# A change to a kernel

A Trainium2 kernel in Tile for eight cores. Each change is traced through the code before it is run; then its result is given, and at the end why.

## The inputs

From the reference program:

~~~python
D_MODEL = 1024
BATCH = 1
SEQ = 256
DEPTH = 2
PLE_DIM = 256
FOX_HEADS = 8
FOX_HEAD_DIM = 64
FOX_WIDTH = FOX_HEADS * FOX_HEAD_DIM
Q_BLOCK = 128
POOL_WINDOWS = (2, 4, 8, 16)
POOL_GROUPS = 4
POOL_GROUP_DIM = 128
POOL_WIDTH = POOL_GROUPS * POOL_GROUP_DIM
GDN_HEADS = 4
GDN_HEAD_DIM = 128
GDN_WIDTH = GDN_HEADS * GDN_HEAD_DIM
GDN_CONV = 4
GDN_CHUNK = 64
N_BRANCHES = 3
IN_SPLITS = (3 * FOX_WIDTH, FOX_HEADS, POOL_WIDTH, 3 * GDN_WIDTH, GDN_HEADS, GDN_HEADS, GDN_WIDTH, N_BRANCHES * D_MODEL)
IN_WIDTH = sum(IN_SPLITS)
PEER_HEADS = 8
PEER_KEYS = 128
PEER_N_EXPERTS = PEER_KEYS * PEER_KEYS
PEER_QUERY_DIM = 256
PEER_HALF = PEER_QUERY_DIM // 2
PEER_TOPK = 16
PEER_TOKEN_BLOCK = 128
DEEPNORM_ALPHA = (2 * DEPTH) ** 0.25
DEEPNORM_BETA = (8 * DEPTH) ** -0.25
LN_EPS = 1e-5
RMS_EPS = 1e-6
L2_EPS = 1e-6
kernel_name = "hybrid_fox_pool_gdn_peer_deepnorm"
~~~

The reference program's inputs, by name, type and shape, before any split over the cores:

~~~text
x: bfloat16 [1, 256, 1024]
p: bfloat16 [2, 1, 256, 256]
w_in: bfloat16 [2, 1024, 7184]
fox_fb: bfloat16 [2, 8]
pool_w: bfloat16 [2, 4, 128, 128]
pool_scale: bfloat16 [2, 512]
gdn_conv: bfloat16 [2, 4, 1, 1536]
gdn_a_log: bfloat16 [2, 4]
gdn_dt_bias: bfloat16 [2, 4]
gdn_norm: bfloat16 [2, 128]
w_branch: bfloat16 [2, 3, 512, 1024]
w_out: bfloat16 [2, 1024, 1024]
ln1_g: bfloat16 [2, 1024]
ln1_b: bfloat16 [2, 1024]
peer_wq: bfloat16 [2, 1024, 2048]
peer_k1: bfloat16 [2, 8, 128, 128]
peer_k2: bfloat16 [2, 8, 128, 128]
peer_u: bfloat16 [2, 16384, 1024]
peer_v: bfloat16 [2, 16384, 1024]
ple_gate: bfloat16 [2, 1024, 1024]
ple_proj: bfloat16 [2, 256, 1024]
ln2_g: bfloat16 [2, 1024]
ln2_b: bfloat16 [2, 1024]
~~~

## The kernel

This version passes the check below. Parts that the changes do not touch are left out, as marked.

~~~python
from contextlib import ExitStack
import ml_dtypes
import numpy as np
import concourse.bass as bass
from concourse import mybir
BF = mybir.dt.bfloat16
F32 = mybir.dt.float32
U32 = mybir.dt.uint32
A = mybir.AluOpType
AF = mybir.ActivationFunctionType
AXX = mybir.AxisListType.X
ALL = ("core_a", "core_b", "hbm")
PAIR = ("core_a", "core_b")
GROUPS = [list(range(8))]
NL = 2
ALPHA = 4 ** 0.25
NEG = -1e30
def input_shard_spec():
    return {
        "fox_fb": (None, ALL),
        "pool_w": (None, PAIR, None, "hbm"),
        "pool_scale": (None, ALL),
# ... lines 23 to 50 left out
        same = (p // (2 * b)) == (f // (2 * b))
# ... lines 52 to 57 left out
        src, dst = t[:, None], t[None, :]
# ... lines 59 to 66 left out
def kernel(tc, ins, outs):
    nc = tc.nc
    V, S, G, T, SP = nc.vector, nc.scalar, nc.gpsimd, nc.tensor, nc.sync
# ... lines 70 to 74 left out
    with ExitStack() as es:
        cst = es.enter_context(tc.sbuf_pool(name="cst", bufs=1))
        wp = es.enter_context(tc.sbuf_pool(name="wp", bufs=1))
# ... lines 78 to 86 left out
        def sb(shape, dt, name, pool=None, **k):
            return (pool or ap_).tile(shape, dt, name=name, tag=k.pop("tag", name), **k)
        def ps(shape, dt=F32, tag="p"):
            return psum[tag].tile(shape, dt, name="ps_" + tag, tag=tag)
        def exchange(dst, src, **pat):
            with tc.collective(replica_groups=GROUPS, shared_outs=[dst], sems=1) as cc:
                (recv,) = cc.sems
                inc = cc.remote_dma_broadcast_einops(dst, src, remote_sem=recv, **pat)
                cc.wait_inc(recv, inc, acquire=[dst])
        bulk = []
        gate = []
        def load(dst, src, pace=4):
            ins_ = SP.dma_start(out=dst, in_=src)
            ins_ = getattr(ins_, "ins", ins_)
            info = mybir.DependencyInfo(mybir.DependencyClass.Sync, mybir.DependencyReason.DATA)
            if gate:
                tc.add_manual_dep(ins_, gate[-1].name, info, reason="start of a bulk load")
            if len(bulk) >= pace:
                tc.add_manual_dep(ins_, bulk[-pace].name, info, reason="pace of bulk loads")
            bulk.append(ins_)
# ... lines 107 to 109 left out
        def preload(func):
            S.activation(junk[:], zero1[:], func)
        def warm(n):
            p = ps([128, 512], tag="t")
            for _ in range(n):
                T.matmul(p[:], lhsT=wz[:, 0:128], rhs=wz[:], start=True, stop=True)
        AG = dict(repeat="R p f -> S p R f")
# ... lines 117 to 123 left out
        S.dma_start(out=mats[:, 0:4, :], in_=mats_d[:, 0:4, :])
# ... lines 125 to 128 left out
        prowb = sb([12, 128], BF, "prowb", cst)
        G.memset(prowb[:], 0.0)
        w_in = ins["w_in"]
        def load_w_in(l):
            def cols(dst, c0, n):
                load(dst, w_in[l, :, bass.ds(c0, n)].rearrange("(k p) c -> p k c", p=128), 2 if l else 6)
            wfba = sb([128, 8, 3], BF, f"wfba{l}", wp)
# ... lines 136 to 143 left out
            if l == 0:
                cv = ins["gdn_conv"]
                def cvrow(dst, c0, n):
                    SP.dma_start(out=dst, in_=cv[:, :, 0, bass.ds(c0, n)].rearrange("l j c -> (l j) c"))
                cvrow(prow[0:8, :], h * 128 + 512, 128)
                cvrow(prow[8:16, :], h * 128, 128)
                cvrow(prow[16:24, 0:64], pid * 64 + 1024, 64)
                cvrow(prow[16:24, 64:128], h * 128 - (pid % 2) * 64 + 1088, 64)
                for i, n in enumerate(("fox_fb", "gdn_a_log", "gdn_dt_bias")):
                    S.dma_start(out=prs[:, i, :], in_=ins[n][:, 0:1].rearrange("l o -> o l").partition_broadcast(128))
            cols(wg[:, :, 128:256], h * 128 + 2056, 128)
            cols(wg[:, :, 256:320], pid * 64 + 3080, 64)
            cols(wg[:, :, 320:384], h * 256 - pid * 64 + 3144, 64)
            if l == 0:
                S.dma_start(out=mats[:, 4:11, :], in_=mats_d[:, 4:11, :])
            for i in range(3):
                cols(wf[:, :, i * 64 : i * 64 + 64], pid * 64 + 512 * i, 64)
            cols(wg[:, :, 384:448], pid * 64 + 3600, 64)
            cols(wpl[:], h * 128 + 1544, 128)
            for i in range(3):
                cols(wgt[:, :, i * 128 : i * 128 + 128], pid * 128 + 4112 + 1024 * i, 128)
            return wfba, wg, wf, wpl, wgt
        w0 = load_w_in(0)
        xo = sb([128, 2, 128], BF, "xo")
        SP.dma_start(out=xo[:], in_=ins["x"][0, :, bass.ds(pid * 128, 128)].rearrange("(b p) c -> p b c", p=128))
        band = sb([128, 2, 256], BF, "band", cst)
        SP.dma_start(out=band[:], in_=band_d[bass.ds((pid // 2) * 256, 256), :].rearrange("(b p) c -> p b c", p=128))
        icnt = sb([128, 256], F32, "icnt", cst)
        SP.dma_start(out=icnt[64:128, :], in_=icnt_d[bass.ds((pid // 2) * 64, 64), :])
        lnr = sb([128, NL, 4, 128], BF, "lnr", tag="e2")
        for i, n in enumerate(("ln1_g", "ln1_b", "ln2_g", "ln2_b")):
            SP.dma_start(out=prowb[2 * i : 2 * i + 2, :], in_=ins[n][:, :])
        SP.dma_start(out=prowb[8:10, 0:64], in_=ins["gdn_norm"][:, :])
        SP.dma_start(out=prowb[10:12, 64:128], in_=ins["pool_scale"][:, :])
        for i, n in enumerate(("ln1_g", "ln1_b", "ln2_g", "ln2_b")):
            SP.dma_start(out=lnr[:, :, i, :], in_=ins[n][:, :].partition_broadcast(128))
        onesb = sb([128, 1], BF, "onesb", cst)
        V.memset(onesb[:], 1.0)
        ones = sb([128, 128], BF, "ones", cst)
        V.memset(ones[:], 1.0)
        wz = sb([128, 512], BF, "wz", cst)
        V.memset(wz[:], 0.0)
        identf = sb([128, 128], F32, "identf", cst)
        V.tensor_copy(identf[:], ident)
        nhalf = sb([128, 2], F32, "nhalf", cst)
        G.memset(nhalf[:], -0.5)
# ... lines 190 to 209 left out
        def make_diag(l, eng):
            dg = sb([128, 12, 128], BF, "dg")
            eng.tensor_tensor(
                dg[:].rearrange("p (c j) f -> p c j f", c=3),
                ident.unsqueeze(1).unsqueeze(1).to_broadcast([128, 3, 4, 128]),
                prm[:].rearrange("p (c l j) -> p l c j", c=3, l=2)[:, l].unsqueeze(3).to_broadcast([128, 3, 4, 128]),
                op=A.mult,
            )
            return dg
# ... lines 219 to 221 left out
        G.iota(iorep[:], [[1, 128], [0, 16]], base=0, channel_multiplier=0, allow_small_or_imprecise_dtypes=True)
        lnf = sb([128, NL, 4, 128], F32, "lnf", cst)
        prmb = sb([128, 12], F32, "prmb", cst)
        zn = sb([128, NL], F32, "zn", cst)
        def late_setup():
            pprm = ps([128, 12], BF, "t")
            T.transpose(pprm[:], prowb[:], ident[0:12, 0:12])
            V.tensor_copy(prmb[:], pprm[:])
            V.tensor_scalar(zn[:], prmb[:, 8:10], 0.5, None, op0=A.mult)
            V.tensor_scalar(ah[:], xo[:], ALPHA, None, op0=A.mult)
            G.tensor_scalar(lnf[:, 0], lnr[:, 0], ALPHA, None, op0=A.mult)
            G.tensor_scalar(lnf[:, 1, 0:2], lnr[:, 1, 0:2], ALPHA, None, op0=A.mult)
            G.tensor_scalar(lnf[:, 1, 2:4], lnr[:, 1, 2:4], 1.0, None, op0=A.mult)
        def load_rest_a(l):
            w = {}
            w["wbA"] = sb([128, 8, 128], BF, f"wbA{l}", wp, tag="wbA")
            w["wbB"] = sb([64, 8, 128], BF, f"wbB{l}", wp, tag="wbB")
            wb = ins["w_branch"]
            for n in range(3):
                dst = w["wbB"][:] if n == 2 else w["wbA"][n * 64 : n * 64 + 64]
                load(dst, wb[l, n].rearrange("(r p) c -> p r c", p=64))
            w["wpw"] = sb([128, 64], BF, f"wpw{l}", wp, tag="wpw")
            load(w["wpw"][:], ins["pool_w"][l, 0])
            w["wo"] = sb([128, 8, 128], BF, f"wo{l}", wp, tag="wo")
            load(w["wo"][:], ins["w_out"][l].rearrange("(k p) c -> p k c", p=128))
            return w
        def load_rest_b(l, w):
            w["wq"] = sb([128, 8, 256], BF, f"wq{l}", wp, tag="wq")
            load(w["wq"][:], ins["peer_wq"][l].rearrange("(k p) c -> p k c", p=128))
            w["kk"] = sb([128, 2, 128], BF, f"kk{l}", wp, tag="kk")
            load(w["kk"][:, 0], ins["peer_k1"][l, 0])
            load(w["kk"][:, 1], ins["peer_k2"][l, 0])
            w["plg"] = sb([128, 8, 128], BF, f"plg{l}", wp, tag="plg")
            load(w["plg"][:], ins["ple_gate"][l].rearrange("(k p) c -> p k c", p=128))
            w["plp"] = sb([128, 2, 128], BF, f"plp{l}", wp, tag="plp")
            load(w["plp"][:], ins["ple_proj"][l].rearrange("(k p) c -> p k c", p=128))
            w["pin"] = sb([128, 2, 256], BF, f"pin{l}", wp, tag="pin")
            load(w["pin"][:], ins["p"][l, 0].rearrange("(b p) c -> p b c", p=128))
            return w
        def load_u(l):
            us = []
            for j in range(16):
                u = sb([128, 1024], BF, f"u{l}_{j}", sp_, tag="ustg")
                load(u[:], ins["peer_u"][l, j * 128 : (j + 1) * 128, :])
                us.append(u)
            return us
        def load_v(l):
            vs = []
            for j in range(16):
                v = sb([128, 1024], BF, f"v{l}_{j}", *((sp_,) if j < 6 else (vp,)), tag="ustg" if j < 6 else "v")
                load(v[:], ins["peer_v"][l, j * 128 : (j + 1) * 128, :])
                vs.append(v)
            return vs
        def small(name, n=2, dt=F32):
            return sb([128, n], dt, name)
        def mixer(l, hT, ah, wts, dg, rest):
            wfba, wg, wf, wpl, wgt = wts
            L = {"rest": rest, "us": us0}
            def proj(dst, w, c0, n, ks=range(8)):
                for k in ks:
                    T.matmul(dst, lhsT=w[:, k, c0 : c0 + n], rhs=hT[:, k, :], start=k == 0, stop=k == 7)
            def blk(b):
                return slice(b * 128, b * 128 + 128)
            def fill_gen():
# ... lines 286 to 300 left out
                thv = sb([128, 256], F32, "thv")
# ... lines 302 to 369 left out
                for n in range(3):
                    if n == 1:
# ... lines 372 to 381 left out
                        exchange(L["ag1"][:], pl1[:], **AG)
                        yield
                    pg = ps([128, 256])
                    proj(pg[:], wgt, n * 128, 128, range(4))
                    yield
                    proj(pg[:], wgt, n * 128, 128, range(4, 8))
                    S.activation(thg[:, n, :], pg[:], AF.Tanh, scale=0.5)
                    yield
                L["uts"] = []
                for j in range(16):
                    if j == 12:
                        L["prep"] = prep_peer(l, L["rest"])
                        yield
                    ut = sb([128, 8, 128], BF, f"ut{l}_{j}", up, tag="ut")
                    p = ps([128, 8, 128], BF, "t")
                    for k in range(8):
                        T.transpose(p[:, k, :], L["us"][j][:, k * 128 : (k + 1) * 128], ident)
                    (V.tensor_copy if j % 2 else S.copy)(ut[:], p[:])
                    L["uts"].append(ut)
                    yield
            fg = fill_gen()
            def fill(n):
                for _ in range(n):
                    if next(fg, "end") == "end":
                        break
            vT = sb([128, 256], BF, "vT")
            fqk = sb([64, 2, 256], BF, "fqk")
# ... lines 409 to 418 left out
            X = sb([128, 2, 2], F32, "spx")
# ... lines 420 to 435 left out
            V.tensor_tensor(ghl[:, 1], gsf[:], ghl[:, 0], op=A.subtract)
            def gcol(dst, kind, mat, b, start=False, stop=False):
                for i in range(2):
                    T.matmul(dst, lhsT=ghl[:, i, kind, b : b + 1].to_broadcast([128, 128]), rhs=mat, start=start and i == 0, stop=stop and i == 1)
# ... lines 440 to 451 left out
            def conv(i):
                pc = ps([128, 256], tag="g")
                for j in range(4):
                    T.matmul(pc[:], lhsT=dg[:, 4 * i + j, :], rhs=xp[:, i, j : j + 256], start=j == 0, stop=j == 3)
                th = sb([128, 256], F32, f"thk{i}")
                S.activation(th[:], pc[:], AF.Tanh, scale=0.5)
                V.scalar_tensor_tensor(kq[:, i, :], th[:], 1.0, pc[:], op0=A.add, op1=A.mult)
# ... lines 459 to 498 left out
            BT = sb([128, 7, 2, 128], BF, "BT", tag="d4")
# ... lines 500 to 568 left out
            on = sb([128, 2, 64], BF, "on")
            for b in range(2):
                V.tensor_scalar(on[:, b, :], po[:, b, 0:64], ft[:, b : b + 1], None, op0=A.mult)
            fill(5)
            pon = ps([64, 256], BF, "g")
            for b in range(2):
                T.transpose(pon[:, blk(b)], on[:, b, :], ident)
# ... lines 576 to 579 left out
            while "ag1" not in L:
                fill(1)
            def branch(w, a, lo, hi):
                p = ps([128, 256], tag="g")
                for R in range(8):
                    T.matmul(p[:], lhsT=w[lo:hi, R, :], rhs=a[lo:hi, R, :], start=R == 0, stop=R == 7)
                return p
            m0 = sb([128, 256], F32, "m0")
            m1 = sb([128, 256], F32, "m1")
            p = branch(rest["wbA"], L["ag1"], 0, 64)
            V.scalar_tensor_tensor(m0[:], thg[:, 0, :], 1.0, p[:], op0=A.add, op1=A.mult)
            p = branch(rest["wbA"], L["ag1"], 64, 128)
            V.scalar_tensor_tensor(m1[:], thg[:, 1, :], 1.0, p[:], op0=A.add, op1=A.mult)
            V.tensor_tensor(m0[:], m0[:], m1[:], op=A.add)
            fill(3)
            p = branch(rest["wbB"], ag2, 0, 64)
            m2 = sb([128, 256], F32, "m2", tag="thv")
            V.scalar_tensor_tensor(m2[:], thg[:, 2, :], 1.0, p[:], op0=A.add, op1=A.mult)
            mg = sb([128, 256], BF, "mg")
            V.tensor_tensor(mg[:], m0[:], m2[:], op=A.add)
            mT = sb([128, 8, 256], BF, "mT", tag="b4")
            exchange(mT[:], mg[:], **AG)
            fill(5)
            y = sb([128, 2, 128], F32, "y")
            for b in range(2):
# ... lines 605 to 609 left out
            return y, L
        def ln_core(l, which, y, bs, gap):
            n = len(bs)
            b0 = bs[0]
            st = sb([128, 2, 6], F32, f"lnst{b0}")
            for i, b in enumerate(bs):
                V.bn_stats(st[:, i, :], y[:, b, :])
            sta = sb([128, 8, 12], F32, f"lnsta{b0}")
            exchange(sta[:, :, 0 : 6 * n], st[:, 0:n].rearrange("p a b -> p (a b)"), **AG)
            gap()
            mv = sb([128, 2, 2], F32, f"lnmv{b0}")
            for i in range(n):
                V.bn_aggr(mv[:, i, :], sta[:, :, 6 * i : 6 * i + 6])
            rstd = small(f"lnrstd{b0}")
            V.tensor_scalar(rstd[:, 0:n], mv[:, 0:n, 1], 1e-5, None, op0=A.add)
            G.tensor_tensor(rstd[:, 0:n], rstd[:, 0:n], nhalf[:, 0:n], op=A.pow)
            xh = sb([128, 2, 128], F32, f"xh{b0}")
            for i, b in enumerate(bs):
                V.tensor_scalar(xh[:, i, :], y[:, b, :], mv[:, i, 0:1], rstd[:, i : i + 1], op0=A.subtract, op1=A.mult)
            return xh
        def ln_rows(l, which, n):
            return [lnf[:, l, 2 * which + i, :].unsqueeze(1).to_broadcast([128, n, 128]) for i in range(2)]
        def ln_T(l, which, xh, n):
            p = ps([128, 2, 128], tag="g")
            for i in range(n):
                T.transpose(p[:, i, :], xh[:, i, :], identf[:])
            c = which * 4 + l
            return p[:, 0:n].rearrange("p a b -> p (a b)"), prmb[:, c : c + 1], prmb[:, c + 2 : c + 3]
        def ln1(l, y, fill):
            xh = ln_core(l, 0, y, (0, 1), lambda: fill(5))
            hi = sb([128, 256], BF, "ho")
            hx = sb([128, 256], F32, "hx", tag="zg")
            lo = sb([128, 256], BF, "hl", tag="pl1")
            p, g, b = ln_T(l, 0, xh, 2)
            S.activation(hi[:, 0:128], p[:, 0:128], AF.Identity, scale=g, bias=b)
            V.tensor_scalar(hi[:, 128:256], p[:, 128:256], g, b, op0=A.mult, op1=A.add)
            S.activation(hx[:, 0:128], p[:, 0:128], AF.Identity, scale=g, bias=b)
            V.tensor_scalar(hx[:, 128:256], p[:, 128:256], g, b, op0=A.mult, op1=A.add)
            V.tensor_tensor(lo[:], hx[:], hi[:], op=A.subtract)
            hT = sb([128, 8, 256], BF, "hT", tag="hT1")
            hL = sb([128, 8, 256], BF, "hL", tag="a4")
            with tc.collective(replica_groups=GROUPS, shared_outs=[hT[:], hL[:]], sems=2) as cc:
                r1, r2 = cc.sems
                i1 = cc.remote_dma_broadcast_einops(hT[:], hi[:], remote_sem=r1, **AG)
                i2 = cc.remote_dma_broadcast_einops(hL[:], lo[:], remote_sem=r2, **AG)
                cc.wait_inc(r1, i1, acquire=[hT[:]])
                cc.wait_inc(r2, i2, acquire=[hL[:]])
            fill(30)
            warm(4)
            ah = sb([128, 2, 128], F32, "ah", tag="ah1")
            rows = ln_rows(l, 0, 2)
            G.tensor_tensor(ah[:], xh[:], rows[0], op=A.mult)
            G.tensor_tensor(ah[:], ah[:], rows[1], op=A.add)
            return hT, ah, hL
        def ln2_block(l, y, b, last, hT, ah):
            xh = ln_core(l, 1, y, (b,), lambda: None)
            yield
            rows = ln_rows(l, 1, 1)
            if last:
                hf = sb([128, 128], F32, f"hf32{b}")
                V.tensor_tensor(hf[:], xh[:, 0], lnf[:, l, 2, :], op=A.mult)
                hb = sb([128, 128], BF, f"hb{b}")
                V.tensor_tensor(hb[:], hf[:], lnf[:, l, 3, :], op=A.add)
                fin = sb([128, 8, 128], BF, f"fin{b}", tag=f"fr{b}")
                exchange(fin[:], hb[:], **AG)
                SP.dma_start(out=out[0, b * 128 : b * 128 + 128, :], in_=fin[:].rearrange("p r c -> p (r c)"))
                return
            p, g, bb = ln_T(l, 1, xh, 1)
            ho = sb([128, 128], BF, f"ho2{b}")
            S.activation(ho[:], p, AF.Identity, scale=g, bias=bb)
            exchange(hT[:, :, b * 128 : b * 128 + 128], ho[:], **AG)
            G.tensor_tensor(ah[:, b, :], xh[:, 0], lnf[:, l, 2, :], op=A.mult)
            G.tensor_tensor(ah[:, b, :], ah[:, b, :], lnf[:, l, 3, :], op=A.add)
        def prep_peer(l, rest):
            kT = sb([128, 2, 128], BF, "kT")
            p = ps([128, 2, 128], BF)
            for i in range(2):
                T.transpose(p[:, i, :], rest["kk"][:, i, :], ident)
            V.tensor_copy(kT[:], p[:])
            p = ps([128, 2, 256], BF)
            for b in range(2):
                for k in range(2):
                    T.transpose(p[:, k, b * 128 : b * 128 + 128], rest["pin"][:, b, k * 128 : k * 128 + 128], ident)
            pT = sb([128, 2, 256], BF, "pT", tag="fqk")
            V.tensor_copy(pT[:], p[:])
            pe = ps([128, 2, 128])
            for b in range(2):
                for k in range(2):
                    T.matmul(pe[:, b, :], lhsT=pT[:, k, b * 128 : b * 128 + 128], rhs=rest["plp"][:, k, :], start=k == 0, stop=k == 1)
            pj = sb([128, 2, 128], F32, "pj")
            V.tensor_scalar(pj[:], pe[:], 0.5, None, op0=A.mult)
            return kT, pj
        def peer(l, hT, hL, ah, L):
            rest, uts = L["rest"], L["uts"]
            kT, pj = L["prep"]
            preload(AF.Gelu)
            gact = sb([128, 16, 256], BF, "gact")
            def act(j0, j1):
                for jp in range(j0, j1):
                    p = ps([128, 2, 256])
                    for jj in range(2):
                        for k in range(8):
                            T.matmul(p[:, jj, :], lhsT=uts[2 * jp + jj][:, k, :], rhs=hT[:, k, :], start=k == 0, stop=k == 7)
                    S.activation(gact[:, 2 * jp : 2 * jp + 2, :], p[:], AF.Gelu)
# ... lines 714 to 727 left out
            for b in range(2):
                for i in range(2):
                    T.matmul(psc_[b][:, i, :], lhsT=qT[:, i, b * 128 : b * 128 + 128], rhs=kT[:, i, :], start=True, stop=False)
                    T.matmul(psc_[b][:, i, :], lhsT=qL[:, i, b * 128 : b * 128 + 128], rhs=kT[:, i, :], start=False, stop=True)
            d3s = {}
            def topk(b):
# ... lines 734 to 736 left out
                for i in range(2):
                    s_, v_, x_, t_ = psc_[b][:, i, :], vals[:, i, :], idx[:, i, :], tmp[:, i, :]
                    V.max(v_[:, 0:8], s_)
                    V.match_replace(t_, v_[:, 0:8], s_, NEG)
                    V.max(v_[:, 8:16], t_)
                cand = sb([128, 16, 16], F32, f"cand{b}", tag=("dec", "pr")[b])
                V.tensor_tensor(
                    cand[:],
                    vals[:, 0, :].unsqueeze(2).to_broadcast([128, 16, 16]),
                    vals[:, 1, :].unsqueeze(1).to_broadcast([128, 16, 16]),
                    op=A.add,
                )
                for i in range(2):
                    s_, v_, x_, t_ = psc_[b][:, i, :], vals[:, i, :], idx[:, i, :], tmp[:, i, :]
                    V.max_index(x_[:, 0:8], v_[:, 0:8], s_)
                    V.max_index(x_[:, 8:16], v_[:, 8:16], t_)
                xr = sb([128, 2, 16, 16], BF, f"xr{b}", tag="xr")
                S.copy(xr[:], idx[:].unsqueeze(3).to_broadcast([128, 2, 16, 16]))
                yield
                tv = sb([128, 16], F32, f"tv{b}")
                pos = sb([128, 16], U32, f"pos{b}")
                ctmp = sb([128, 256], F32, "ctmp", tag="thv")
                c_ = cand[:].rearrange("p a b -> p (a b)")
                V.max(tv[:, 0:8], c_)
                V.match_replace(ctmp[:], tv[:, 0:8], c_, NEG)
                V.max(tv[:, 8:16], ctmp[:])
                V.max_index(pos[:, 0:8], tv[:, 0:8], c_)
                V.max_index(pos[:, 8:16], tv[:, 8:16], ctmp[:])
                ntm = small(f"ntm{b}", 1)
                V.tensor_scalar(ntm[:], tv[:, 0:1], -1.0, None, op0=A.mult)
                wt = sb([128, 16], F32, f"wt{b}")
                wsum = small(f"wsum{b}", 1)
                G.tensor_scalar(ntm[:], ntm[:], 0.5, None, op0=A.mult)
                th = sb([128, 16], F32, f"wth{b}")
                S.activation(th[:], tv[:], AF.Tanh, bias=ntm[:], scale=0.5)
                yield
                G.tensor_scalar(wt[:], th[:], 1.0, None, op0=A.add)
                G.tensor_scalar(th[:], th[:], -1.0, 1.0, op0=A.mult, op1=A.add)
                kd = sb([128, 2, 16], U32, f"kd{b}")
                V.tensor_scalar(kd[:, 0, :], pos[:], 4, None, op0=A.logical_shift_right)
                V.tensor_scalar(kd[:, 1, :], pos[:], 15, None, op0=A.bitwise_and)
                kf = sb([128, 2, 16], BF, f"kf{b}")
                V.tensor_copy(kf[:], kd[:])
                eq = sb([128, 2, 16, 16], BF, f"eq{b}", tag="eq")
                V.tensor_tensor(
                    eq[:],
                    kf[:].unsqueeze(2).to_broadcast([128, 2, 16, 16]),
                    iorep[:, 0:16, :].unsqueeze(1).to_broadcast([128, 2, 16, 16]),
                    op=A.is_equal,
                )
                V.reciprocal(th[:], th[:])
                G.tensor_tensor(wt[:], wt[:], th[:], op=A.mult)
                V.tensor_tensor(eq[:], eq[:], xr[:], op=A.mult)
                R3 = sb([128, 3, 16], BF, f"R3{b}")
                n = 8
                while n > 1:
                    V.tensor_tensor(eq[:, :, 0:n, :], eq[:, :, 0:n, :], eq[:, :, n : 2 * n, :], op=A.add)
                    n //= 2
                V.tensor_tensor(R3[:, 0:2, :], eq[:, :, 0, :], eq[:, :, 1, :], op=A.add)
                V.tensor_reduce(wsum[:], wt[:], axis=AXX, op=A.add)
                V.reciprocal(wsum[:], wsum[:])
                V.tensor_scalar(R3[:, 2, :], wt[:], wsum[:], None, op0=A.mult)
                yield
                pr3 = ps([16, 3, 128], BF, "t")
                for f in range(3):
                    T.transpose(pr3[:, f, :], R3[:, f, :], ident)
                src3 = sb([16, 8, 3, 16], BF, f"src3{b}")
                V.tensor_copy(src3[:], pr3[:].rearrange("p f (s t) -> p s f t", s=8))
                d3 = sb([128, 3, 16], BF, f"d3{b}")
                exchange(d3[:].rearrange("p a b -> p (a b)"), src3[:].rearrange("p s f t -> p s (f t)"), rearrange="R j S f -> S (R j) f")
                d3s[b] = d3
            Wr, OO = {}, {}
            def onehots(b):
                def bc(f):
                    return d3s[b][:, f, :].unsqueeze(1).to_broadcast([128, 128, 16])
                O2 = sb([128, 128, 16], BF, "O2", tag="a4")
                V.tensor_tensor(O2[:], iorep[:], bc(1), op=A.is_equal)
                O1 = sb([128, 128, 16], BF, "O1", tag="b4")
                V.tensor_tensor(O1[:], iorep[:], bc(0), op=A.is_equal)
                V.tensor_tensor(O1[:], O1[:], bc(2), op=A.mult)
                OO[b] = O2, O1
            def build_w(b):
                O2, O1 = OO[b]
                Ws = sb([128, 8, 16, 16], BF, f"Ws{b}", tag=("d4", "Ws1")[b])
                for q in range(4):
                    p = ps([128, 4, 128], tag="g")
                    for t in range(4):
                        T.matmul(p[:, t, :], lhsT=O2[:, :, 4 * q + t], rhs=O1[:, :, 4 * q + t], start=True, stop=True)
                    dst = Ws[:].rearrange("p s i t -> p t (s i)")[:, 4 * q : 4 * q + 4, :]
                    (S.copy if q % 2 else V.tensor_copy)(dst, p[:])
                wr = sb([128, 8, 256], BF, f"Wr{b}", tag=("c4", "Wr1")[b])
                exchange(wr[:], Ws[:].rearrange("p s i t -> p s (i t)"), **A2A)
                Wr[b] = wr
            def gate_mul(b):
                gb = gact[:, :, b * 128 : b * 128 + 128].rearrange("p j (r t) -> p j r t", t=16)
                wb = Wr[b][:].rearrange("p r (j t) -> p j r t", t=16)
                for q in range(4):
                    V.tensor_tensor(gb[:, 4 * q : 4 * q + 4], gb[:, 4 * q : 4 * q + 4], wb[:, 4 * q : 4 * q + 4], op=A.mult)
            base = sb([128, 2, 128], F32, "base", tag="thz")
            def ple():
                ppg = ps([128, 2, 128])
                for b in range(2):
                    for k in range(8):
                        T.matmul(ppg[:, b, :], lhsT=hT[:, k, b * 128 : b * 128 + 128], rhs=rest["plg"][:, k, :], start=k == 0, stop=k == 7)
                thp = sb([128, 2, 128], F32, "thp", tag="kqs")
                S.activation(thp[:], ppg[:], AF.Tanh, scale=0.5)
                G.tensor_tensor(base[:], thp[:], pj[:], op=A.mult)
                G.tensor_tensor(base[:], base[:], pj[:], op=A.add)
                G.tensor_tensor(base[:], base[:], ah[:], op=A.add)
            def step(g):
                next(g, None)
            tk = [topk(0), topk(1)]
            act(1, 2)
            step(tk[0])
            act(2, 3)
            step(tk[0])
            act(3, 4)
            step(tk[0])
            step(tk[0])
            act(4, 5)
            step(tk[1])
            onehots(0)
            act(5, 7)
            build_w(0)
            step(tk[1])
            act(7, 8)
            step(tk[1])
            ple()
            step(tk[1])
            gate_mul(0)
            y = sb([128, 2, 128], F32, "y2", tag="y")
            frs = []
            nhT = nah = None
            if l < NL - 1:
                nhT = sb([128, 8, 256], BF, "hT", tag="hT0")
                nah = sb([128, 2, 128], F32, "ah", tag="ah0")
            def finish(b):
                p = ps([128, 128], tag="g")
                for R in range(8):
                    T.matmul(p[:], lhsT=ident, rhs=frs[b][:, R, :], start=R == 0, stop=R == 7)
                V.tensor_tensor(y[:, b, :], base[:, b, :], p[:], op=A.add)
                yield from ln2_block(l, y, b, l == NL - 1, nhT, nah)
            fin0 = finish(0)
            for b in range(2):
                fo = sb([128, 8, 128], BF, f"fo{b}", tag=("thg", "e2")[b])
                pv = [ps([128, 512]) for _ in range(2)]
                for j in range(16):
                    if b == 0 and j == 2:
                        onehots(1)
                    if b == 0 and j == 12:
                        build_w(1)
                    if b and j == 6:
                        next(fin0, None)
                    if b and j == 13:
                        next(fin0, None)
                    for hf in range(2):
                        T.matmul(pv[hf][:], lhsT=gact[:, j, b * 128 : b * 128 + 128], rhs=vs[j][:, hf * 512 : hf * 512 + 512], start=j == 0, stop=j == 15)
                for hf in range(2):
                    (S.copy if hf else V.tensor_copy)(fo[:].rearrange("p s c -> p (s c)")[:, hf * 512 : hf * 512 + 512], pv[hf][:])
                fr = sb([128, 8, 128], BF, f"fr{b}")
                exchange(fr[:], fo[:], **A2A)
                frs.append(fr)
                if b == 0:
                    gate_mul(1)
            warm(8)
            for _ in finish(1):
                warm(6)
            if l < NL - 1:
                warm(8)
            return nhT, nah, nxt
        rest0 = load_rest_a(0)
        us0 = load_u(0)
        load_rest_b(0, rest0)
        with tc.manual_schedule(engines={mybir.EngineType.PE, mybir.EngineType.DVE, mybir.EngineType.Activation}):
            nxt = (w0, dg, rest0)
            for l in range(NL):
                y, L = mixer(l, hT, ah, *nxt)
                hT, ah, hL = ln1(l, y, L["fill"])
                hT, ah, nxt = peer(l, hT, hL, ah, L)
~~~

## The check

Each version is built for the chip and then run in the instruction-level simulator with its race detector on. The run must end, and the outputs must be finite and agree with the reference within bounds. A version can fail by a data race, a semaphore race, a deadlock, NaN or inf, wrong values, a read of memory that it has not written, or a refusal by the build. The simulator fills memory that was never written with NaN and refuses most reads of bytes that still belong to an earlier tile. Tile gives a tile its slot at its first write; tiles of one tag take their slots in the order in which the code first writes them, while other ready work may be reordered; a deadlock over slots is found when the kernel is built.

## Change 1, to the kernel above

~~~diff
--- before.py
+++ after.py
@@ -156,6 +156,10 @@
             cols(wg[:, :, 320:384], h * 256 - pid * 64 + 3144, 64)
             if l == 0:
                 S.dma_start(out=mats[:, 4:11, :], in_=mats_d[:, 4:11, :])
+                for i, n in enumerate(("ln1_g", "ln1_b", "ln2_g", "ln2_b")):
+                    SP.dma_start(out=prowb[2 * i : 2 * i + 2, :], in_=ins[n][:, :])
+                SP.dma_start(out=prowb[8:10, 0:64], in_=ins["gdn_norm"][:, :])
+                SP.dma_start(out=prowb[10:12, 64:128], in_=ins["pool_scale"][:, :])
             for i in range(3):
                 cols(wf[:, :, i * 64 : i * 64 + 64], pid * 64 + 512 * i, 64)
             cols(wg[:, :, 384:448], pid * 64 + 3600, 64)
@@ -170,13 +174,7 @@
         SP.dma_start(out=band[:], in_=band_d[bass.ds((pid // 2) * 256, 256), :].rearrange("(b p) c -> p b c", p=128))
         icnt = sb([128, 256], F32, "icnt", cst)
         SP.dma_start(out=icnt[64:128, :], in_=icnt_d[bass.ds((pid // 2) * 64, 64), :])
-        lnr = sb([128, NL, 4, 128], BF, "lnr", tag="e2")
-        for i, n in enumerate(("ln1_g", "ln1_b", "ln2_g", "ln2_b")):
-            SP.dma_start(out=prowb[2 * i : 2 * i + 2, :], in_=ins[n][:, :])
-        SP.dma_start(out=prowb[8:10, 0:64], in_=ins["gdn_norm"][:, :])
-        SP.dma_start(out=prowb[10:12, 64:128], in_=ins["pool_scale"][:, :])
-        for i, n in enumerate(("ln1_g", "ln1_b", "ln2_g", "ln2_b")):
-            SP.dma_start(out=lnr[:, :, i, :], in_=ins[n][:, :].partition_broadcast(128))
+        lnr = sb([128, NL, 4, 128], BF, "lnr", tag="Wr1")
         onesb = sb([128, 1], BF, "onesb", cst)
         V.memset(onesb[:], 1.0)
         ones = sb([128, 128], BF, "ones", cst)
@@ -229,9 +227,6 @@
             V.tensor_copy(prmb[:], pprm[:])
             V.tensor_scalar(zn[:], prmb[:, 8:10], 0.5, None, op0=A.mult)
             V.tensor_scalar(ah[:], xo[:], ALPHA, None, op0=A.mult)
-            G.tensor_scalar(lnf[:, 0], lnr[:, 0], ALPHA, None, op0=A.mult)
-            G.tensor_scalar(lnf[:, 1, 0:2], lnr[:, 1, 0:2], ALPHA, None, op0=A.mult)
-            G.tensor_scalar(lnf[:, 1, 2:4], lnr[:, 1, 2:4], 1.0, None, op0=A.mult)
         def load_rest_a(l):
             w = {}
             w["wbA"] = sb([128, 8, 128], BF, f"wbA{l}", wp, tag="wbA")
@@ -242,21 +237,21 @@
                 load(dst, wb[l, n].rearrange("(r p) c -> p r c", p=64))
             w["wpw"] = sb([128, 64], BF, f"wpw{l}", wp, tag="wpw")
             load(w["wpw"][:], ins["pool_w"][l, 0])
+            w["kk"] = sb([128, 2, 128], BF, f"kk{l}", wp, tag="kk")
+            load(w["kk"][:, 0], ins["peer_k1"][l, 0])
+            load(w["kk"][:, 1], ins["peer_k2"][l, 0])
+            w["plp"] = sb([128, 2, 128], BF, f"plp{l}", wp, tag="plp")
+            load(w["plp"][:], ins["ple_proj"][l].rearrange("(k p) c -> p k c", p=128))
+            w["pin"] = sb([128, 2, 256], BF, f"pin{l}", wp, tag="pin")
+            load(w["pin"][:], ins["p"][l, 0].rearrange("(b p) c -> p b c", p=128))
             w["wo"] = sb([128, 8, 128], BF, f"wo{l}", wp, tag="wo")
             load(w["wo"][:], ins["w_out"][l].rearrange("(k p) c -> p k c", p=128))
             return w
         def load_rest_b(l, w):
             w["wq"] = sb([128, 8, 256], BF, f"wq{l}", wp, tag="wq")
             load(w["wq"][:], ins["peer_wq"][l].rearrange("(k p) c -> p k c", p=128))
-            w["kk"] = sb([128, 2, 128], BF, f"kk{l}", wp, tag="kk")
-            load(w["kk"][:, 0], ins["peer_k1"][l, 0])
-            load(w["kk"][:, 1], ins["peer_k2"][l, 0])
             w["plg"] = sb([128, 8, 128], BF, f"plg{l}", wp, tag="plg")
             load(w["plg"][:], ins["ple_gate"][l].rearrange("(k p) c -> p k c", p=128))
-            w["plp"] = sb([128, 2, 128], BF, f"plp{l}", wp, tag="plp")
-            load(w["plp"][:], ins["ple_proj"][l].rearrange("(k p) c -> p k c", p=128))
-            w["pin"] = sb([128, 2, 256], BF, f"pin{l}", wp, tag="pin")
-            load(w["pin"][:], ins["p"][l, 0].rearrange("(b p) c -> p b c", p=128))
             return w
         def load_u(l):
             us = []
@@ -389,9 +384,12 @@
                     yield
                 L["uts"] = []
                 for j in range(16):
-                    if j == 12:
-                        L["prep"] = prep_peer(l, L["rest"])
+                    if j == 3:
+                        pg = prep_peer(l, L["rest"], L)
+                        next(pg, None)
                         yield
+                    if j == 5:
+                        next(pg, None)
                     ut = sb([128, 8, 128], BF, f"ut{l}_{j}", up, tag="ut")
                     p = ps([128, 8, 128], BF, "t")
                     for k in range(8):
@@ -569,7 +567,7 @@
             on = sb([128, 2, 64], BF, "on")
             for b in range(2):
                 V.tensor_scalar(on[:, b, :], po[:, b, 0:64], ft[:, b : b + 1], None, op0=A.mult)
-            fill(5)
+            fill(4)
             pon = ps([64, 256], BF, "g")
             for b in range(2):
                 T.transpose(pon[:, blk(b)], on[:, b, :], ident)
@@ -591,7 +589,7 @@
             p = branch(rest["wbA"], L["ag1"], 64, 128)
             V.scalar_tensor_tensor(m1[:], thg[:, 1, :], 1.0, p[:], op0=A.add, op1=A.mult)
             V.tensor_tensor(m0[:], m0[:], m1[:], op=A.add)
-            fill(3)
+            fill(1)
             p = branch(rest["wbB"], ag2, 0, 64)
             m2 = sb([128, 256], F32, "m2", tag="thv")
             V.scalar_tensor_tensor(m2[:], thg[:, 2, :], 1.0, p[:], op0=A.add, op1=A.mult)
@@ -630,21 +628,21 @@
         def ln_rows(l, which, n):
             return [lnf[:, l, 2 * which + i, :].unsqueeze(1).to_broadcast([128, n, 128]) for i in range(2)]
         def ln_T(l, which, xh, n):
-            p = ps([128, 2, 128], tag="g")
+            p = [ps([128, 128], tag="g") for _ in range(n)]
             for i in range(n):
-                T.transpose(p[:, i, :], xh[:, i, :], identf[:])
+                T.transpose(p[i][:], xh[:, i, :], identf[:])
             c = which * 4 + l
-            return p[:, 0:n].rearrange("p a b -> p (a b)"), prmb[:, c : c + 1], prmb[:, c + 2 : c + 3]
+            return p, prmb[:, c : c + 1], prmb[:, c + 2 : c + 3]
         def ln1(l, y, fill):
-            xh = ln_core(l, 0, y, (0, 1), lambda: fill(5))
+            xh = ln_core(l, 0, y, (0, 1), lambda: fill(6))
             hi = sb([128, 256], BF, "ho")
             hx = sb([128, 256], F32, "hx", tag="zg")
             lo = sb([128, 256], BF, "hl", tag="pl1")
             p, g, b = ln_T(l, 0, xh, 2)
-            S.activation(hi[:, 0:128], p[:, 0:128], AF.Identity, scale=g, bias=b)
-            V.tensor_scalar(hi[:, 128:256], p[:, 128:256], g, b, op0=A.mult, op1=A.add)
-            S.activation(hx[:, 0:128], p[:, 0:128], AF.Identity, scale=g, bias=b)
-            V.tensor_scalar(hx[:, 128:256], p[:, 128:256], g, b, op0=A.mult, op1=A.add)
+            S.activation(hi[:, 0:128], p[0][:], AF.Identity, scale=g, bias=b)
+            V.tensor_scalar(hi[:, 128:256], p[1][:], g, b, op0=A.mult, op1=A.add)
+            S.activation(hx[:, 0:128], p[0][:], AF.Identity, scale=g, bias=b)
+            V.tensor_scalar(hx[:, 128:256], p[1][:], g, b, op0=A.mult, op1=A.add)
             V.tensor_tensor(lo[:], hx[:], hi[:], op=A.subtract)
             hT = sb([128, 8, 256], BF, "hT", tag="hT1")
             hL = sb([128, 8, 256], BF, "hL", tag="a4")
@@ -655,7 +653,10 @@
                 cc.wait_inc(r1, i1, acquire=[hT[:]])
                 cc.wait_inc(r2, i2, acquire=[hL[:]])
             fill(30)
-            warm(4)
+            if l == 0:
+                G.tensor_scalar(lnf[:, 0], lnr[:, 0], ALPHA, None, op0=A.mult)
+                G.tensor_scalar(lnf[:, 1, 0:2], lnr[:, 1, 0:2], ALPHA, None, op0=A.mult)
+                G.tensor_scalar(lnf[:, 1, 2:4], lnr[:, 1, 2:4], 1.0, None, op0=A.mult)
             ah = sb([128, 2, 128], F32, "ah", tag="ah1")
             rows = ln_rows(l, 0, 2)
             G.tensor_tensor(ah[:], xh[:], rows[0], op=A.mult)
@@ -676,11 +677,11 @@
                 return
             p, g, bb = ln_T(l, 1, xh, 1)
             ho = sb([128, 128], BF, f"ho2{b}")
-            S.activation(ho[:], p, AF.Identity, scale=g, bias=bb)
+            S.activation(ho[:], p[0][:], AF.Identity, scale=g, bias=bb)
             exchange(hT[:, :, b * 128 : b * 128 + 128], ho[:], **AG)
             G.tensor_tensor(ah[:, b, :], xh[:, 0], lnf[:, l, 2, :], op=A.mult)
             G.tensor_tensor(ah[:, b, :], ah[:, b, :], lnf[:, l, 3, :], op=A.add)
-        def prep_peer(l, rest):
+        def prep_peer(l, rest, L):
             kT = sb([128, 2, 128], BF, "kT")
             p = ps([128, 2, 128], BF)
             for i in range(2):
@@ -692,13 +693,14 @@
                     T.transpose(p[:, k, b * 128 : b * 128 + 128], rest["pin"][:, b, k * 128 : k * 128 + 128], ident)
             pT = sb([128, 2, 256], BF, "pT", tag="fqk")
             V.tensor_copy(pT[:], p[:])
+            yield
             pe = ps([128, 2, 128])
             for b in range(2):
                 for k in range(2):
                     T.matmul(pe[:, b, :], lhsT=pT[:, k, b * 128 : b * 128 + 128], rhs=rest["plp"][:, k, :], start=k == 0, stop=k == 1)
             pj = sb([128, 2, 128], F32, "pj")
             V.tensor_scalar(pj[:], pe[:], 0.5, None, op0=A.mult)
-            return kT, pj
+            L["prep"] = kT, pj
         def peer(l, hT, hL, ah, L):
             rest, uts = L["rest"], L["uts"]
             kT, pj = L["prep"]
@@ -737,8 +739,11 @@
                 for i in range(2):
                     s_, v_, x_, t_ = psc_[b][:, i, :], vals[:, i, :], idx[:, i, :], tmp[:, i, :]
                     V.max(v_[:, 0:8], s_)
+                    yield
                     V.match_replace(t_, v_[:, 0:8], s_, NEG)
+                    yield
                     V.max(v_[:, 8:16], t_)
+                    yield
                 cand = sb([128, 16, 16], F32, f"cand{b}", tag=("dec", "pr")[b])
                 V.tensor_tensor(
                     cand[:],
@@ -746,37 +751,47 @@
                     vals[:, 1, :].unsqueeze(1).to_broadcast([128, 16, 16]),
                     op=A.add,
                 )
+                yield
                 for i in range(2):
                     s_, v_, x_, t_ = psc_[b][:, i, :], vals[:, i, :], idx[:, i, :], tmp[:, i, :]
                     V.max_index(x_[:, 0:8], v_[:, 0:8], s_)
+                    yield
                     V.max_index(x_[:, 8:16], v_[:, 8:16], t_)
+                    yield
                 xr = sb([128, 2, 16, 16], BF, f"xr{b}", tag="xr")
                 S.copy(xr[:], idx[:].unsqueeze(3).to_broadcast([128, 2, 16, 16]))
-                yield
                 tv = sb([128, 16], F32, f"tv{b}")
                 pos = sb([128, 16], U32, f"pos{b}")
                 ctmp = sb([128, 256], F32, "ctmp", tag="thv")
                 c_ = cand[:].rearrange("p a b -> p (a b)")
                 V.max(tv[:, 0:8], c_)
+                yield
                 V.match_replace(ctmp[:], tv[:, 0:8], c_, NEG)
+                yield
                 V.max(tv[:, 8:16], ctmp[:])
+                yield
                 V.max_index(pos[:, 0:8], tv[:, 0:8], c_)
+                yield
                 V.max_index(pos[:, 8:16], tv[:, 8:16], ctmp[:])
+                yield
                 ntm = small(f"ntm{b}", 1)
                 V.tensor_scalar(ntm[:], tv[:, 0:1], -1.0, None, op0=A.mult)
+                yield
                 wt = sb([128, 16], F32, f"wt{b}")
                 wsum = small(f"wsum{b}", 1)
                 G.tensor_scalar(ntm[:], ntm[:], 0.5, None, op0=A.mult)
                 th = sb([128, 16], F32, f"wth{b}")
                 S.activation(th[:], tv[:], AF.Tanh, bias=ntm[:], scale=0.5)
-                yield
                 G.tensor_scalar(wt[:], th[:], 1.0, None, op0=A.add)
                 G.tensor_scalar(th[:], th[:], -1.0, 1.0, op0=A.mult, op1=A.add)
                 kd = sb([128, 2, 16], U32, f"kd{b}")
                 V.tensor_scalar(kd[:, 0, :], pos[:], 4, None, op0=A.logical_shift_right)
+                yield
                 V.tensor_scalar(kd[:, 1, :], pos[:], 15, None, op0=A.bitwise_and)
+                yield
                 kf = sb([128, 2, 16], BF, f"kf{b}")
                 V.tensor_copy(kf[:], kd[:])
+                yield
                 eq = sb([128, 2, 16, 16], BF, f"eq{b}", tag="eq")
                 V.tensor_tensor(
                     eq[:],
@@ -784,17 +799,24 @@
                     iorep[:, 0:16, :].unsqueeze(1).to_broadcast([128, 2, 16, 16]),
                     op=A.is_equal,
                 )
+                yield
                 V.reciprocal(th[:], th[:])
+                yield
                 G.tensor_tensor(wt[:], wt[:], th[:], op=A.mult)
                 V.tensor_tensor(eq[:], eq[:], xr[:], op=A.mult)
+                yield
                 R3 = sb([128, 3, 16], BF, f"R3{b}")
                 n = 8
                 while n > 1:
                     V.tensor_tensor(eq[:, :, 0:n, :], eq[:, :, 0:n, :], eq[:, :, n : 2 * n, :], op=A.add)
+                    yield
                     n //= 2
                 V.tensor_tensor(R3[:, 0:2, :], eq[:, :, 0, :], eq[:, :, 1, :], op=A.add)
+                yield
                 V.tensor_reduce(wsum[:], wt[:], axis=AXX, op=A.add)
+                yield
                 V.reciprocal(wsum[:], wsum[:])
+                yield
                 V.tensor_scalar(R3[:, 2, :], wt[:], wsum[:], None, op0=A.mult)
                 yield
                 pr3 = ps([16, 3, 128], BF, "t")
@@ -802,6 +824,7 @@
                     T.transpose(pr3[:, f, :], R3[:, f, :], ident)
                 src3 = sb([16, 8, 3, 16], BF, f"src3{b}")
                 V.tensor_copy(src3[:], pr3[:].rearrange("p f (s t) -> p s f t", s=8))
+                yield
                 d3 = sb([128, 3, 16], BF, f"d3{b}")
                 exchange(d3[:].rearrange("p a b -> p (a b)"), src3[:].rearrange("p s f t -> p s (f t)"), rearrange="R j S f -> S (R j) f")
                 d3s[b] = d3
@@ -823,7 +846,7 @@
                     for t in range(4):
                         T.matmul(p[:, t, :], lhsT=O2[:, :, 4 * q + t], rhs=O1[:, :, 4 * q + t], start=True, stop=True)
                     dst = Ws[:].rearrange("p s i t -> p t (s i)")[:, 4 * q : 4 * q + 4, :]
-                    (S.copy if q % 2 else V.tensor_copy)(dst, p[:])
+                    (V.tensor_copy if q == 3 else S.copy)(dst, p[:])
                 wr = sb([128, 8, 256], BF, f"Wr{b}", tag=("c4", "Wr1")[b])
                 exchange(wr[:], Ws[:].rearrange("p s i t -> p s (i t)"), **A2A)
                 Wr[b] = wr
@@ -846,24 +869,21 @@
             def step(g):
                 next(g, None)
             tk = [topk(0), topk(1)]
-            act(1, 2)
-            step(tk[0])
-            act(2, 3)
-            step(tk[0])
-            act(3, 4)
-            step(tk[0])
-            step(tk[0])
-            act(4, 5)
-            step(tk[1])
+            order = [0] * 3 + [0, 1] * 60
+            n_act = 1
+            for n, b in enumerate(order):
+                if n % 9 == 0 and n_act < 6:
+                    act(n_act, n_act + 1)
+                    n_act += 1
+                step(tk[b])
             onehots(0)
-            act(5, 7)
+            act(6, 7)
             build_w(0)
-            step(tk[1])
+            onehots(1)
             act(7, 8)
-            step(tk[1])
+            build_w(1)
+            gate_mul(0)
             ple()
-            step(tk[1])
-            gate_mul(0)
             y = sb([128, 2, 128], F32, "y2", tag="y")
             frs = []
             nhT = nah = None
@@ -881,10 +901,6 @@
                 fo = sb([128, 8, 128], BF, f"fo{b}", tag=("thg", "e2")[b])
                 pv = [ps([128, 512]) for _ in range(2)]
                 for j in range(16):
-                    if b == 0 and j == 2:
-                        onehots(1)
-                    if b == 0 and j == 12:
-                        build_w(1)
                     if b and j == 6:
                         next(fin0, None)
                     if b and j == 13:
@@ -898,14 +914,18 @@
                 frs.append(fr)
                 if b == 0:
                     gate_mul(1)
-            warm(8)
+            if l < NL - 1:
+                warm(8)
             for _ in finish(1):
-                warm(6)
+                if l < NL - 1:
+                    warm(6)
             if l < NL - 1:
                 warm(8)
             return nhT, nah, nxt
         rest0 = load_rest_a(0)
         us0 = load_u(0)
+        for i, n in enumerate(("ln1_g", "ln1_b", "ln2_g", "ln2_b")):
+            SP.dma_start(out=lnr[:, :, i, :], in_=ins[n][:, :].partition_broadcast(128))
         load_rest_b(0, rest0)
         with tc.manual_schedule(engines={mybir.EngineType.PE, mybir.EngineType.DVE, mybir.EngineType.Activation}):
             nxt = (w0, dg, rest0)
~~~

### Trace

1. The hunks, in order.
   - `load_w_in`: six `prowb` DMAs move in, under `l == 0`.
   - `lnr`: tag `e2` becomes `Wr1`; its DMAs move after `load_u(0)`.
   - `late_setup`: the three `lnf` scalings move into `ln1`, at `l == 0`, replacing `warm(4)`.
   - `kk`, `plp`, `pin` loads move from `load_rest_b` to `load_rest_a`.
   - `fill_gen`: `prep_peer` becomes a two-part generator, run at j = 3 and j = 5.
   - `fill(5)` becomes 4, `fill(3)` becomes 1, the gap fill 5 becomes 6.
   - `ln_T`: one PSUM tile of tag `g` becomes n tiles.
   - `topk`: a `yield` after nearly every Vector instruction; `build_w`: another split of copies.
   - `peer`: `order = [0] * 3 + [0, 1] * 60` interleaves `topk(0)` and `topk(1)`; onehots and build_w for b = 1 move before the output loop; some `warm` calls become conditional.

2. `prowb`. Does the move run before the tile exists? `prowb = sb([12, 128], ...)` and its memset precede `w0 = load_w_in(0)`, so the name is bound and Tile orders the DMAs behind the memset. Rows 0 to 7, 8 to 9 and 10 to 11 are written as before, and `late_setup` reads them. Closed.

3. `lnr` in `Wr1`. It takes 2·4·128·2 = 2048 bytes; `Wr1` takes 8·256·2 = 4096. The four DMAs write i = 0..3 before any read. The readers are the three `G.tensor_scalar(lnf...)` in `ln1`, traced before `peer` reaches the `wr` of `build_w(1)`. `lnf` is next read by `G.tensor_tensor(ah[:], xh[:], rows[0], ...)`, traced after those writes. Closed among the printed users of the tag.

4. `prep_peer`. The first `next(pg, None)` writes `kT` and `pT`; the second, at j = 5, writes `pj` and then `L["prep"]`. The name `pg` earlier held a PSUM tile, whose last read precedes j = 0. `kk`, `pin` and `plp` are loaded by `load_rest_a`, called before the layer-0 mixer. `fill(30)` can run the generator to its end: after the `ag1` yield there remain 2 + 2 + 17 = 21 yields. Closed for these operands; the `fqk` readers behind `pT`'s slot lie partly in left-out lines.

5. Fewer fills. `thg[:, 1, :]` and `thg[:, 2, :]` are read by `m1` and `m2`. Relative to the `ag1` yield, slice 1 is written by the second resume and slice 2 by the fourth. The new code has one resume fewer before `m1` and three fewer before `m2`. The resumes made earlier sit in left-out lines, so this stays open and carries no weight.

6. `ln_T`. Could two `g` tiles lock? The second transpose waits at worst for the readers of `p[0]`, which are `hi[:, 0:128]` and `hx[:, 0:128]` on ScalarE. Neither needs `p[1]`. That is safe with any number of banks.

7. The `topk` pieces, numbered by `yield`. 1 to 6 are the two max/replace/max runs, 7 is `cand`, 8 to 11 the max_index calls. 12 writes `xr` and `tv`; 13 writes `ctmp`; 14 and 16 read `ctmp`; 17 is `ntm`; 18 holds the Tanh `th` and `kd[:, 0]`; 19 and 20 are `kd[:, 1]` and `kf`. 21 writes `eq`; 22 is the reciprocal of `th`; 23 is `eq * xr`. 24 to 26 are the halvings n = 8, 4, 2; 27 reads `eq` into `R3`; 28 to 30 finish `R3`; 31 is `src3`; 32 is the exchange.

8. The order by hand. The first three trips run pieces 1, 2, 3 of b = 0. Then come 0:4, 1:1, 0:5, 1:2 and so on. In the middle come 0:15, 1:12 and 0:16, 1:13. Later come 0:24, 1:21, 0:25. At the end 0:32 is followed by 1:29, and b = 1 finishes alone. So b = 1 always trails by three pieces.

9. Tags both blocks share: `ctmp` uses `thv`, `xr` uses `xr`, `eq` uses `eq`. For `ctmp`, block 1 writes at 1:13, directly after the last read of block 0's at 0:16. That one closes exactly. For `xr`, block 1 writes after 0:15, while block 0's last read is 0:23. For `eq`, block 1 writes at 1:21, after 0:24, while block 0's tile is still used in 0:25, 0:26 and 0:27. The question is whether these tags have two slots.

10. The `bufs` of `ap_` is in left-out lines; can it be 2? Visible default-pool tags, bytes per partition: `gact` 8192; `hT0`, `hT1` 8192; `a4`, `b4`, `c4`, `d4`, `Ws1`, `Wr1` 24576; `thg`, `e2` at least 4096; `fr0`, `fr1` 4096; `dg` 3072; `ah0`, `ah1` 2048; `xh0`, `xh1` 2048; `m0`, `m1` 2048; `y`, `thv`, `thz`, `kqs`, `zg` 5120; `dec`, `pr` at least 2048; `xr`, `eq` 2048. The sum is 67584, doubled 135168. Outside it, 16 `ut` tiles are live together through `act`: 32768. The 16 `vs` tiles are all read by both b loops: 32768. The weight tags add about 32768. The total is 233472 bytes, 228 KiB, before constants. The Trainium skill's SBUF page gives about 208 KiB usable on trn2. The passing version therefore has one slot per `ap_` tag, and no printed hunk alters that. The explicit per-block tags (`("dec", "pr")[b]`, `("d4", "Ws1")[b]`) agree.

11. Following `eq` with one slot. `manual_schedule` covers DVE, so VectorE keeps traced order. The `is_equal` of 1:21 must wait for release of block 0's `eq`. That release needs the VectorE additions of 0:25, 0:26 and the `R3` add of 0:27, all behind 1:21 on the same queue. VectorE waits on itself: a cycle.

12. `xr` closes a cycle even sooner. `S.copy(xr...)` of 1:12 is the first write of block 1's tile and waits for `eq * xr` of 0:23 on VectorE. Activation is also in manual order, so block 0's Tanh of 0:18 stands behind that copy. The `V.reciprocal(th[:], th[:])` of 0:22 needs that Tanh through GpSimd, and 0:23 stands behind 0:22. The old code avoided both, since all four steps of `tk[0]` were traced before the first step of `tk[1]`.

13. Remaining places. `onehots(1)` follows `build_w(0)`, whose matmuls are the last readers of `a4` and `b4`, so that slot order is sound. The `build_w` copies run on ScalarE and VectorE, both able to read PSUM. `gate_mul(0)` reads `Wr[0]` after its exchange, and `warm` only feeds scratch PSUM.

14. Weighing: the fill counts (step 5) are only possible trouble, resting on unseen lines. The slot cycles of steps 11 and 12 hold on every schedule, since both engines involved are held to traced order. The forecast is a deadlock over the `xr` and `eq` slots, found when the kernel is built.

Verdict before the run: it deadlocks (chance of passing: 6 in 100).

### Result

The version deadlocked.

~~~text
concourse.bass_interp.DeadlockException: Deadlock detected!
Tile xr1_1293 (needed by I-1294, InstTensorCopy from kernel.py::762) is waiting for a slot of tag 'xr' of pool 'act' (bufs=1); all of that tag's slots are held by xr0_1281.
If the tiles on a line above must be live at the same time, raise bufs= for their tag or give some of them another tag.
Core 0, ins I-1316, InstActivation from kernel.py::715 deadlocked waiting for instruction I-1294, InstTensorCopy from kernel.py::762 to start in instruction I-1316
Core 0, ins I-1326, InstActivation from kernel.py::784 deadlocked waiting for instruction I-1316, InstActivation from kernel.py::715 to start in instruction I-1326
Core 0, ins I-1327, InstTensorScalarPtr from kernel.py::785 deadlocked waiting for instruction I-1326, InstActivation from kernel.py::784 to complete in instruction I-1327
Core 0, ins I-1328, InstTensorScalarPtr from kernel.py::786 deadlocked waiting for instruction I-1327, InstTensorScalarPtr from kernel.py::785 to complete in instruction I-1328
Core 0, ins I-1328, InstTensorScalarPtr from kernel.py::786 deadlocked waiting for instruction I-1326, InstActivation from kernel.py::784 to complete in instruction I-1328
Core 0, ins I-1353, InstActivation from kernel.py::715 deadlocked waiting for instruction I-1326, InstActivation from kernel.py::784 to start in instruction I-1353
Core 0, ins I-1362, InstActivation from kernel.py::784 deadlocked waiting for instruction I-1353, InstActivation from kernel.py::715 to start in instruction I-1362
Core 0, ins I-1363, InstTensorScalarPtr from kernel.py::785 deadlocked waiting for instruction I-1362, InstActivation from kernel.py::784 to complete in instruction I-1363
Core 0, ins I-1364, InstTensorScalarPtr from kernel.py::786 deadlocked waiting for instruction I-1363, InstTensorScalarPtr from kernel.py::785 to complete in instruction I-1364
Core 0, ins I-1364, InstTensorScalarPtr from concourse/ke
~~~

## Trying a fix

Step 12 found the fault, and step 11 its twin: tile xr1_1293 waits for the only slot of tag 'xr' (bufs=1), held by xr0_1281, so I-1294, the copy at line 762, blocks I-1316 and through it the Tanh I-1326. The repair must give block 1 its own slot for `xr` and for `eq`.

~~~diff
--- before.py
+++ after.py
@@ -759,5 +759,5 @@
                     V.max_index(x_[:, 8:16], v_[:, 8:16], t_)
                     yield
-                xr = sb([128, 2, 16, 16], BF, f"xr{b}", tag="xr")
+                xr = sb([128, 2, 16, 16], BF, f"xr{b}", tag=("xr", "Wr1")[b])
                 S.copy(xr[:], idx[:].unsqueeze(3).to_broadcast([128, 2, 16, 16]))
                 tv = sb([128, 16], F32, f"tv{b}")
@@ -793,5 +793,5 @@
                 V.tensor_copy(kf[:], kd[:])
                 yield
-                eq = sb([128, 2, 16, 16], BF, f"eq{b}", tag="eq")
+                eq = sb([128, 2, 16, 16], BF, f"eq{b}", tag=("eq", "Ws1")[b])
                 V.tensor_tensor(
                     eq[:],
~~~

Block 1's tiles no longer wait for block 0's. Each takes 1024 bytes in an existing 4096-byte slot, so space does not grow. Their last reads, at 1:23 and 1:27, precede `build_w(1)`, which first writes `Ws1` and then `Wr1`; `lnr` is read before, in `ln1`. The risks are hidden users of these tags in left-out lines and the fill counts of step 5, which the deadlock may have hidden. A pass is more likely than not. Chance of passing: 77 in 100.

The patched version passed the check.

The run confirms that separate slots for block 1's `xr` and `eq` end the deadlock; it does not test either hunk alone, and the patched version was not run on a chip. The patch cures the fault and keeps the interleaving. `ctmp` still shares `thv`: "Block 1's tiles no longer wait for block 0's" holds for `xr` and `eq` only, and the order of step 9 keeps that wait harmless. The fear of hidden users in left-out lines did not come true. That the repair "must" give block 1 its own slots says too much: by the same rule, an order that traces 0:23 before 1:12 and 0:27 before 1:21 has no such cycle either.

## Why change 1 failed

The rule that decides is the one in the check's description: a tile gets its slot at its first write, and with one slot that write waits for the last use of the tile before it. `manual_schedule` adds that VectorE and ScalarE keep traced order, so neither can run the releasing work first. Before change 1, all four `step(tk[0])` calls were traced before the first `step(tk[1])`.

On a chip. The build stops while the instructions are being ordered, so no program exists and nothing reaches a chip.

The trace in hindsight. The forecast was right, and step 12 decided it. The Gelu of `act(4, 5)`, issued at n = 27, stands between the copy and the Tanh; it only lengthens the chain.

Steps 7 and 8 hold on a recount: 32 pieces and a lag of three. So do the sums of step 10, 67584 bytes for the listed tags and 233472 in all. That step inferred one slot although the pool's lines are left out; the message prints bufs=1 for `xr`.

The `eq` cycle of step 11 follows from the same code, but the message reports only the `xr` wait, and no run tested `eq` alone. The list in step 9 leaves out the PSUM tag `t` of `pr3`, which both blocks also use. Block 0's tile is written and last read in 0:31, traced before 1:31, so it adds no cycle.

The doubts of step 4 on `fqk` and of step 5 on the fill counts rested on left-out lines. The patched version keeps both places as change 1 left them, and the check met no fault there.

To carry over. When two generators are interleaved on engines held to traced order, compare, for each tag that both use, the piece where the second first writes its tile with the piece where the first last uses its own. With one slot, a first write issued before that last use deadlocks if the use stands behind the write on the same queue or through other engines.
